# A change to a kernel

A Trainium2 kernel in Tile. Each change is traced through the code before it is run; then its result is given, and at the end why.

## The inputs

From the reference program:

~~~python
D_MODEL = 1024
BATCH = 1
SEQ = 256
DEPTH = 2
CTX_LEN = 256
GRID_W = 64
EPS = 1e-6
F32 = jnp.float32
HY_WIDTH = D_MODEL // 2
HY_ORDER = 2
HY_IN = (HY_ORDER + 1) * HY_WIDTH
HY_SHORT = 3
HY_BANDS = 16
HY_EMB = 2 * HY_BANDS + 1
HY_HIDDEN = 64
HY_DECAY_SLOW = -math.log(1e-2) / 1.5
HY_DECAY_FAST = -math.log(1e-2) / 0.3
HEAD_DIM = 64
N_Q_HEADS = (D_MODEL // 2) // HEAD_DIM
N_KV_HEADS = N_Q_HEADS // 4
Q_PER_KV = N_Q_HEADS // N_KV_HEADS
ATTN_WIDTH = N_Q_HEADS * HEAD_DIM
KV_WIDTH = N_KV_HEADS * HEAD_DIM
IN_EVEN = HY_IN + ATTN_WIDTH + 2 * KV_WIDTH
MIX_EVEN = HY_WIDTH + ATTN_WIDTH
ROPE_THETA = 10000.0
Q_BLOCK = 128
D_FF = 256 * ((8 * D_MODEL // 3 + 255) // 256)
S5_WIDTH = D_MODEL
S5_GROUP = 16
S5_GROUPS = S5_WIDTH // S5_GROUP
S5_STATE = 64
S5_DT_MIN = 1e-3
S5_DT_MAX = 1e-1
N_EXPERTS = 8
TOP_K = 2
D_FF_EXPERT = 7 * D_MODEL // 2
N_EVEN = (DEPTH + 1) // 2
N_ODD = DEPTH // 2
kernel_name = 'hybrid_hyena_gqa_s5_moe_dit'
~~~

The reference program's inputs, by name, type and shape:

~~~text
x: float32 [1, 256, 1024]
c: float32 [1, 1024]
ctx: float32 [1, 256, 1024]
c_ctx: float32 [1024]
ada_w: float32 [2, 1024, 6144]
ada_b: float32 [2, 6144]
norm_mix_pre: float32 [2, 1024]
norm_mix_post: float32 [2, 1024]
norm_ffn_pre: float32 [2, 1024]
norm_ffn_post: float32 [2, 1024]
ev_w_in: float32 [1, 1024, 2304]
ev_hy_conv_w: float32 [1, 3, 1536]
ev_hy_conv_b: float32 [1, 1536]
ev_hy_f_w1: float32 [1, 33, 64]
ev_hy_f_b1: float32 [1, 64]
ev_hy_f_w2: float32 [1, 64, 64]
ev_hy_f_b2: float32 [1, 64]
ev_hy_f_wout: float32 [1, 64, 2048]
ev_hy_freq: float32 [1, 64]
ev_hy_skip: float32 [1, 2, 512]
ev_q_norm: float32 [1, 64]
ev_k_norm: float32 [1, 64]
ev_w_out: float32 [1, 1024, 1024]
ev_ffn_w_gate: float32 [1, 1024, 2816]
ev_ffn_w_up: float32 [1, 1024, 2816]
ev_ffn_w_down: float32 [1, 2816, 1024]
od_w_in: float32 [1, 1024, 1024]
od_s5_lambda_re: float32 [1, 2, 64, 64]
od_s5_lambda_im: float32 [1, 2, 64, 64]
od_s5_log_step: float32 [1, 2, 64]
od_s5_b_re: float32 [1, 2, 64, 64, 16]
od_s5_b_im: float32 [1, 2, 64, 64, 16]
od_s5_c_re: float32 [1, 2, 64, 16, 64]
od_s5_c_im: float32 [1, 2, 64, 16, 64]
od_s5_d: float32 [1, 1024]
od_glu_w_a: float32 [1, 1024, 1024]
od_glu_w_b: float32 [1, 1024, 1024]
od_router: float32 [1, 1024, 8]
od_moe_w_gate: float32 [1, 8, 1024, 3584]
od_moe_w_up: float32 [1, 8, 1024, 3584]
od_moe_w_down: float32 [1, 8, 3584, 1024]
~~~

## The kernel

This version passes the check below. Parts that the changes do not touch are left out, as marked.

~~~python
import math
from contextlib import ExitStack
import numpy as np
import concourse.bass as bass
import concourse.tile as tile
from concourse import mybir
F32 = mybir.dt.float32
F32R = mybir.dt.float32r
BF16 = mybir.dt.bfloat16
I32 = mybir.dt.int32
AF = mybir.ActivationFunctionType
OP = mybir.AluOpType
AX = mybir.AxisListType
PSUM = bass.MemoryType.PSUM
P = 128
D = 1024
KD = D // P
TOK = 512
# ... lines 19 to 21 left out
NE = 8
FFE = 3584
def build(tc, A, out, stages=("s0", "mix0", "ffn0", "mix1", "moe"), dbg=None):
    nc = tc.nc
    V, S, G, T, SY = nc.vector, nc.scalar, nc.gpsimd, nc.tensor, nc.sync
    dbg = dbg or {}
    es = ExitStack()
    def open_pool(st, name, bufs=1, space=None, side=None):
# ... lines 30 to 34 left out
        return st.enter_context(tc.tile_pool(name=name, bufs=bufs, **kw))
# ... lines 36 to 48 left out
    def bank(name, tag="b", n=None):
        return W_["ps"].tile([P, 512], F32, tag=tag, name=name, bufs=n or W_["n"])
    def fbank(name):
        return psf.tile([P, 512], F32, tag="f", name=name, bufs=1)
# ... lines 53 to 69 left out
    ident = cpk[:, 0:128]
    ones = cpk[:, 128:256]
    tri = cpk[:, 256:384]
    iota = cpk[:, 384:512]
# ... lines 74 to 80 left out
    for i, nm in enumerate(("ev_hy_freq", "ev_hy_f_b1", "ev_hy_f_b2")):
# ... lines 82 to 100 left out
    def prow(r, n, src, w=P):
        G.dma_start(rows[r:r + n, 0:w], src)
    def param_cols():
        pc = fbank("pc")
        T.transpose(pc[:, 0:P], rows, ident)
# ... lines 106 to 109 left out
    def raw_tile():
        if W_["first"]:
            return W_["first"].pop(0)()
        W_["ring"].append(W_["ring"].pop(0))
        return W_["ring"][-1]()
    def more_raw(*tiles):
        ts = [lambda t=t: t for t in tiles]
        W_["ring"] += ts
        return ts
    def kload(w2d, k0, c0, n):
        nk = 2048 // n
# ... lines 121 to 126 stand in the diff
        for i in range(2):
            h = W_["p"].tile([P, 1024], F32R, tag="wh", name="wh", bufs=W_["hl"])
            l = W_["p"].tile([P, 1024], F32R, tag="wl", name="wl", bufs=W_["hl"])
            m = min(n - i * 1024, 1024)
            if m <= 0:
                break
            split_to(h[:, 0:m], l[:, 0:m], w[:, i * 1024:i * 1024 + m], eng)
            hl.append((h, l))
        def get(o, n):
            h, l = hl[o // 1024]
            o %= 1024
            return h[:, o:o + n], l[:, o:o + n]
        return get
    def mm3(b, aH, aL, bH, bL, start, stop):
        T.matmul(b, aH, bH, start=start, stop=False)
        T.matmul(b, aL, bH, start=False, stop=False)
        T.matmul(b, aH, bL, start=False, stop=stop)
    def sqrt_table(after):
        d = sm.tile([P, 1], F32, tag="sqt", name="sqt")
        S.activation(d, after, AF.Sqrt, scale=0.0, bias=epsc)
    def split_to(h, l, src, eng=None):
        S.activation(h, src, AF.Copy)
        (eng or V).tensor_tensor(l, src, h.bitcast(F32), op=OP.subtract)
    def rsqrt_(ss, n, inv_n, name, bias=None):
        v = sm.tile([P, n], F32, tag="rv%d" % n, name="rv")
        y = sm.tile([P, n], F32, tag=name, name="ry")
        q = sm.tile([P, n], F32, tag="rq%d" % n, name="rq")
        S.activation(q, ss, AF.Sqrt, scale=inv_n, bias=epsc if bias is None else bias)
        V.tensor_scalar(v, ss, inv_n, EPS if bias is None else bias, OP.mult, OP.add)
        V.reciprocal(y, q)
        V.tensor_tensor(q, y, y, op=OP.mult)
# ... lines 158 to 162 left out
    def ada_pair(layer, p):
# ... lines 164 to 166 left out
        cs = slice(p * 2 * D, (p + 1) * 2 * D)
# ... lines 168 to 185 left out
        V.tensor_tensor(rb, b, rb, op=OP.add)
# ... lines 187 to 201 left out
    def gate_rows(layer, chunk, tp, streams=(0, 1)):
# ... lines 203 to 213 left out
    def prenorm(t, x_, xs, mod, h2, tp, perm=False):
        hH, hL = h2
        s = t // 2
        ss = sm.tile([P, 1], F32, tag="pss", name="pss")
        sq = tp.tile([P, D], BF16, tag="sq", name="sq")
        S.activation(sq, x_, AF.Square, accum_out=ss)
# ... lines 220 to 222 left out
        Gc, sh = mod()
        for kh in range(2):
# ... lines 225 to 241 left out
            if perm:
                o = s * 32 + (t % 2) * 16
                dst = [h[:, ks, :].rearrange("p k (j c) -> p k j c", j=8)[:, :, :, o:o + 16] for h in (hH, hL)]
# ... lines 245 to 248 left out
    def prenorm_all(mod, h2, tp, perm=False):
# ... lines 250 to 254 left out
    def boundary(t, x_, b2, rowg, mod, h2, tp, perm=False, store=None):
# ... lines 256 to 259 left out
        xs = tp.tile([P, D], F32, tag="xs", name="xs", bufs=2)
        yield from prenorm(t, x_, xs, lambda: mod, h2, tp, perm)
    def token_major(hH, hL, W, c0, cb_=None, gets=None):
        bs = [bank("tm") for _ in range(4)]
        for u in range(2):
            get = gets[u] if gets else wsplit(kload(W, 4 * u, c0, 512))
            for t in range(4):
                for kk in range(4):
                    k = 4 * u + kk
                    mm3(bs[t], hH[:, k, t * P:(t + 1) * P], hL[:, k, t * P:(t + 1) * P],
                        *get(kk * 512, 512), k == 0, k == KD - 1)
                if cb_ is not None:
                    cb_()
        return bs
    xd = [tc.dram_tile([4, P, D], F32, name="xd%d" % i) for i in range(3)]
    cur = [None]
    def xload(tp, ts=(0, 1, 2, 3)):
        xr = tp.tile([P, len(ts), D], F32, tag="xr", name="xr")
        for i, t in enumerate(ts):
            S.dma_start(xr[:, i, :], tok_src(t) if cur[0] is None else xd[cur[0]][t])
        return xr
    def xstore(xr, i, ts=(0, 1, 2, 3)):
        for j, t in enumerate(ts):
            SY.dma_start(xd[i][t], xr[:, j, :])
        cur[0] = i
    def postnorm(x_, b2, rowg, tp, ss=None, tmt=None, out_=None, eng=None):
        if ss is None:
            ss = [None, None]
# ... lines 288 to 294 stand in the diff
            tm = tmt() if tmt else tp.tile([P, 512], F32, tag="ptm", name="ptm", bufs=2)
            (eng or V).tensor_tensor(tm, b2[h], rowg[:, h * 512:(h + 1) * 512], op=OP.mult)
            tms.append(tm)
        r = rsqrt_(ss[1], 1, 1.0 / D, "prs", s0)
        for h in range(2):
            cs = slice(h * 512, (h + 1) * 512)
            V.scalar_tensor_tensor(x_[:, cs], tms[h], r, x_[:, cs], OP.mult, OP.add)
            if out_ is not None:
                (SY, S)[h].dma_start(out_[:, cs], x_[:, cs])
    def sumsq(b, tp, tag="psq", n=1):
        ss = sm.tile([P, 1], F32, tag="qss", name="qss", bufs=4)
        sq = tp.tile([P, 512], BF16, tag=tag, name="psq", bufs=n)
        S.activation(sq, b, AF.Square, accum_out=ss)
        return ss
    NG = 64
    dE = tc.dram_tile([P, NG, 256], F32, name="dE")
    dF = tc.dram_tile([P, NG, 256], F32, name="dF")
    dT = tc.dram_tile([P, 8, NG, 16], F32, name="dT")
    dA = tc.dram_tile([P, 5, 2, 2 * NG], F32, name="dA")
    TWO_PI = 2.0 * math.pi
    C1 = float(np.float32(6.28125))
    C2 = float(np.float32(TWO_PI - 6.28125))
    PI_LO = float(np.float32(3.1415925))
# ... lines 318 to 324 left out
    def s5_prep():
        with tc.tile_pool(name="s5c", bufs=1) as pc_, ExitStack() as es5:
            PEt = pc_.tile([P, 3, NG, 8], F32, name="PEt")
            PFt = pc_.tile([P, 3, NG, 8], F32, name="PFt")
            co = pc_.tile([P, 2, NG], F32, name="co")
# ... lines 330 to 332 left out
            def s5_rows(g8):
                gs = slice(g8 * 8, g8 * 8 + 8)
                crow = pc_.tile([P, 2, P], F32, tag="crow", name="crow", bufs=2)
                bb = pc_.tile([P, 2, 8, 16], F32, tag="bb", name="bb", bufs=2)
# ... lines 337 to 343 left out
            with tc.tile_pool(name="s5a", bufs=1) as pa:
# ... lines 345 to 434 left out
            for g8 in range(8):
                gs = slice(g8 * 8, g8 * 8 + 8)
                crow, bb = rows_.pop(g8)
# ... lines 438 to 510 left out
            with tc.tile_pool(name="s5d", bufs=1) as pd:
# ... lines 512 to 535 left out
        V.tensor_tensor(hid(f), b, sg, op=OP.mult)
# ... lines 537 to 539 left out
        get = [wsplit(kload(W, 0, 0, 256)) for W in (Fg, Fu)]
# ... lines 541 to 552 left out
    if "mix0" in stages:
        es0, es1, esB = ExitStack(), ExitStack(), ExitStack()
        open_ps(esB, "psB", 6)
        if True:
# ... lines 557 to 599 left out
                h = fp.tile([P, 256], F32, tag="sh%d" % j, name="sh")
# ... lines 601 to 801 left out
            def conv_spec(src, o):
                Y = lt.tile([P, 4, 512], F32, tag="Y", name="Y")
                cs = slice(o * 512, (o + 1) * 512)
                get = wsplit(src.rearrange("p t c -> p (t c)"), 1024)
# ... lines 806 to 839 left out
            def attn(s, h):
                hh, a = h // 4, h % 4
                nk = 2 if s == 0 else 4
# ... lines 843 to 863 left out
            def attn_pv(s, h, PT):
                hh = h // 4
                nk = 2 if s == 0 else 4
# ... lines 867 to 895 left out
        hq = open_pool(esQ, "hq", side="right")
        op_ = open_pool(esD, "wo")
# ... lines 898 to 903 left out
        for p in range(2):
            ys = {}
            for h in range(2):
                bs = [bank("o", "o", 4) for _ in range(2)]
                for u in range(2):
                    get = wsplit(kload(Wo, 4 * u, h * 512, 512))
# ... lines 910 to 928 left out
    if "ffn0" in stages:
# ... lines 930 to 933 left out
        if "mix0" not in stages:
# ... lines 935 to 940 left out
            hq = open_pool(esQ, "hq", side="right")
# ... lines 942 to 944 left out
        gu = open_pool(es2, "gu")
# ... lines 946 to 952 left out
        for f2 in range(1, NFT // 2):
            sgs = []
            for W in (Fg, Fu):
                get = wsplit(kload(W, 0, f2 * 256, 256))
# ... lines 957 to 977 left out
        for p in range(2):
            xr = xload(dp, (2 * p, 2 * p + 1))
            bs = [[bank("dn", "dn", 4) for _ in range(2)] for t in range(2)]
            for f2 in range(NFT // 2):
                get = wsplit(kload(Fd, 2 * f2, 0, 1024))
                dd = []
                for f in range(2):
                    dH = dp.tile([P, 256], F32R, tag="dH", name="dH", bufs=4)
                    dL = dp.tile([P, 256], F32R, tag="dL", name="dL", bufs=4)
# ... lines 987 to 1008 left out
        if "mix1" in stages:
            od0 = [wsplit(kload(A["od_w_in"][0], 4 * u, 0, 512), eng=G) for u in range(2)]
# ... lines 1011 to 1016 left out
    R_, rr = {}, {}
    def route_operands(tp):
        rt = tp.tile([P, KD, NE], F32, name="rt")
        S.dma_start(rt, A["od_router"][0].rearrange("(k p) e -> p k e", p=P))
        Gr, shr = mod_cols(1, 3, gffn1)
        Rm = cp.tile([P, KD, 32], F32, name="Rm")
        G.memset(Rm, 0.0)
        V.tensor_tensor(Rm[:, :, 0:NE], rt, Gr[:, :, 1:2].to_broadcast([P, KD, NE]), op=OP.mult)
        shB = tp.tile([P, KD, P], F32, tag="ct1", name="shB")
        V.tensor_copy(shB, shr[:, :, 1:2].to_broadcast([P, KD, P]))
        b = fbank("cr")
        for k in range(KD):
            T.matmul(b[:, 0:NE], shB[:, k, :], rt[:, k, :], start=(k == 0), stop=(k == KD - 1))
        crow = cp.tile([P, NE], F32, name="crow")
        V.tensor_copy(crow, b[:, 0:NE])
        R_.update(Rm=Rm, crow=crow, G=Gr[:, :, 1:2], sh=shr[:, :, 1:2])
    def route_setup(mp, tp, hf):
        hfS = hp.tile([P, 2, 2, D], F32R, tag="hH", name="hfS")
        R_.update(tp=tp, hf=hf, hfH=hfS[:, 0], hfL=hfS[:, 1])
# ... lines 1036 to 1042 stand in the diff
        xT = tp.tile([P, KD, P], F32, tag="xT", name="xT", bufs=2)
        for k4 in range(2):
            b = bank("xT", "y", 2)
            for k in range(4):
                T.transpose(b[:, k * P:(k + 1) * P], x_[:, (k4 * 4 + k) * P:(k4 * 4 + k + 1) * P], ident)
            o, i_ = xT[:, k4 * 4:k4 * 4 + 4, :], b.rearrange("p (k t) -> p k t", k=4)
            if k4:
                V.tensor_copy(o, i_)
            else:
                S.activation(o, i_, AF.Copy)
        ss = sm.tile([P, 1], F32, tag="pss", name="pss")
        sq = tp.tile([P, D], BF16, tag="sq", name="sq")
        S.activation(sq, x_, AF.Square, accum_out=ss)
        r = rsqrt_(ss, 1, 1.0 / D, "prs")
        b = bank("lg", "y", 2)
        for kk in range(2):
            for j in range(4):
                k = kk * 4 + j
                T.matmul(b[32 * j:32 * j + 32, 0:P], R_["Rm"][:, k, :], xT[:, k, :], start=(kk == 0), stop=(kk == 1))
        pt = tp.tile([P, P], F32, tag="lgp", name="lgp", bufs=2)
        S.activation(pt, b[:, 0:P], AF.Copy)
        T.matmul(b[:, P:P + NE], pt, psel, start=True, stop=True)
        V.scalar_tensor_tensor(lg[:, t, :], b[:, P:P + NE], r, R_["crow"], OP.mult, OP.add)
        sh3 = [P, NE, NE]
        c1 = tp.tile([P, NE, NE], F32, tag="c1", name="c1", bufs=2)
        c2 = tp.tile([P, NE, NE], F32, tag="c2", name="c2", bufs=2)
        lo = lg[:, t, :].unsqueeze(1).to_broadcast(sh3)
        le = lg[:, t, :].unsqueeze(2).to_broadcast(sh3)
        V.tensor_tensor(c2, lo, le, op=OP.is_equal)
        V.tensor_tensor(c1, lo, le, op=OP.is_gt)
        V.tensor_tensor(c2, c2, R_["tie"], op=OP.mult)
        V.tensor_tensor(c1, c1, c2, op=OP.add)
        V.tensor_reduce(rk[:, t, :], c1, axis=AX.X, op=OP.add)
        V.tensor_scalar(sel[:, t, :], rk[:, t, :], 1.5, None, OP.is_lt)
        b = bank("pos", "y", 2)
        T.matmul(b[:, 0:NE], tri, sel[:, t, :], start=True, stop=(t == 0))
        if t:
            T.matmul(b[:, 0:NE], ones, sel[:, 0, :], start=False, stop=True)
        V.scalar_tensor_tensor(posm[:, t, :], b[:, 0:NE], 1.0, sel[:, t, :], OP.add, OP.mult)
        rr[t] = r
    def route_rows(t, x_):
        for h in range(2):
            cs = slice(h * 512, (h + 1) * 512)
            hf = R_["hf"][:, t, cs]
            S.activation(hf, x_[:, cs], AF.Copy, scale=rr[t])
            split_to(R_["hfH"][:, t, cs], R_["hfL"][:, t, cs], hf, G)
    def route_slots(tp, e2):
# ... lines 1090 to 1101 stand in the diff
            V.tensor_tensor(tq, lg, m[i], op=OP.mult)
            V.tensor_reduce(v[i], tq, axis=AX.X, op=OP.add)
        V.tensor_tensor(v[1], v[1], v[0], op=OP.subtract)
        S.activation(v[1], v[1], AF.Exp)
        V.tensor_scalar(v[0], v[1], 1.0, None, OP.add)
        V.reciprocal(v[0], v[0])
        V.tensor_tensor(v[1], v[1], v[0], op=OP.mult)
# ... lines 1109 to 1127 stand in the diff
            V.tensor_scalar(dst, src, g, sh, OP.mult, OP.add)
        else:
            S.activation(dst, src, AF.Identity, scale=g, bias=sh)
    def hd_tile():
        hds[0] ^= 1
# ... lines 1133 to 1150 stand in the diff
    if "mix1" in stages:
        if "ffn0" not in stages:
            open_ps(es6, "psT", 4)
            fill.append(ada_pair(1, 0))
            fill.append(s5_prep())
            drain()
            Gm, shm = mod_cols(1, 0, gmix[1])
            tp = open_pool(es6, "pn1")
            hq = open_pool(esQ, "hq", side="right")
            h2 = hH, hL = h_tiles(hq)
            prenorm_all(mod_cols(1, 0, gmix[1]), h2, tp, True)
# ... lines 1162 to 1164 left out
        mp = open_pool(es3, "m1")
        ax = mp.tile([P, 5, 2, NG, 2], F32, name="axl")
        some = more_raw(mp.tile([P, 2048], F32, name="rw"))
        S.dma_start(ax.rearrange("p l w g r -> p l w (g r)"), dA)
        U = []
        for h in range(2):
            U.append(mp.tile([P, 32 * 64 + 64], F32, tag="U%d" % h, name="U"))
            G.memset(U[h][:, 32 * 64:], 0.0)
        XS, St = {}, {}
        HG = NG // 2
        def evac(dst, src, act):
            if act:
                S.activation(dst, src, AF.Copy)
            else:
                V.tensor_copy(dst, src)
        def s5_in(h, cb_=None):
            utm = mp.tile([P, HG, 4, 16], F32, tag="utm", name="utm")
            bs = token_major(hH, hL, A["od_w_in"][0], h * 512, cb_, None if h else od0)
            for jp in range(4):
                evac(utm[:, :, jp, :], bs[jp].rearrange("p (g k) -> p g k", g=HG), jp % 2 or h)
            for q in range(4):
                b = bank("ut")
                for w in range(4):
                    gp = q * 4 + w
# ... lines 1189 to 1300 left out
        GLU = ("od_glu_w_b", "od_glu_w_a")
        glb, part = {}, {}
        def glu_part(bs, h, ab, u, start, stop, cb_=None, ts=(0, 1), get=None, eng=None):
            if get is None:
                get = wsplit(kload(A[GLU[ab]][0], 4 * u, h * 512, 512), eng=eng)
# ... lines 1306 to 1344 left out
        def glu_head(h, ab):
            bs = glb[h, ab] = [bank("gl", "gl", 4) for _ in range(2)]
# ... lines 1347 to 1362 left out
        moep = open_pool(esZ, "moe")
# ... lines 1364 to 1371 left out
        def glu_act(h, ab, t):
# ... lines 1373 to 1378 left out
            else:
                V.tensor_tensor(o, o, b, op=OP.mult)
                ssv[t][h] = sumsq(o, gp_)
        for h, ab in ((0, 0), (0, 1)):
            if not h:
                glb[h, ab] = ([fbank("gl"), psa.tile([P, 512], F32, tag="a", name="gl", bufs=1)] if ab else
                              [bank("gl", "y", 2) for _ in range(2)])
# ... lines 1386 to 1388 left out
        get = [wsplit(kload(A[GLU[ab]][0], 4, 512, 512)) for ab in range(2)]
        route_setup(moep, gp_, hf)
        for t in range(2):
            glu_part(glb[1, 0], 1, 0, 1, False, True, None, (t,), get[0])
            glu_act(1, 0, t)
        sqrt_table(ov[1][:, 1, 0:1])
        for t in range(2):
            glu_part(glb[1, 1], 1, 1, 1, False, True, None, (t,), get[1])
            glu_act(1, 1, t)
            if t == 0:
                presplit = moe_first(sp, [gw])
            postnorm(xr[:, t, :], [ov[t][:, 0, :], ov[t][:, 1, :]], gm1, gp_, ssv[t], hd_tile)
            route_tile(t, xr[:, t, :])
            if t == 0:
                presplit()
# ... lines 1404 to 1423 stand in the diff
            modulate(xg[:, k, 0:P], b[:, 0:P], k, True)
        def wdyn(W, k0, c0, n):
            nk = 2048 // n
            w = raw_tile()
            SY.dma_start(w.rearrange("p (k c) -> p k c", k=nk),
                         W[bass.ds(ei, 1), k0 * P:(k0 + nk) * P, c0:c0 + n].rearrange("o (k p) c -> p (o k) c", p=P))
            return w
        yb = [bank("oy", "yb") for _ in range(2)]
# ... lines 1432 to 1438 stand in the diff
                        k = 4 * u + kk
                        T.matmul(b, xg[:, k, 0:P], w[:, kk * 512:(kk + 1) * 512], start=(k == 0), stop=(k == KD - 1))
                bs.append(b)
            hd = hd_tile()
            S.activation(hd, bs[0], AF.Silu)
            V.tensor_tensor(hd, bs[1], hd, op=OP.mult)
# ... lines 1445 to 1451 stand in the diff
                for f2 in range(2):
                    f = 2 * u + f2
                    for h in range(2):
                        cs = slice(f2 * 1024 + h * 512, f2 * 1024 + (h + 1) * 512)
                        T.matmul(yb[h], hT[:, f * P:(f + 1) * P], w[:, cs], start=(c == 0 and f == 0),
                                 stop=(c == NC - 1 and f == 3))
        y = hq.tile([P, D], F32, tag="hL", name="oy")
        for h in range(2):
# ... lines 1460 to 1466 stand in the diff
    if "moe" in stages:
        es4 = ExitStack()
        if "mix1" not in stages:
            prow(40, 8, A["norm_ffn_pre"][1].rearrange("(k p) -> k p", p=P))
            param_cols()
            for c in (1, 2):
                fill.append(ada_pair(1, c))
            drain()
            moep = open_pool(esZ, "moe")
            xr = xload(moep, (2, 3))
            hq = open_pool(esQ, "hq", side="right")
            moe_space()
            sp = hq.tile([P, 2, 2048], F32, tag="hL", name="sp")
            moe_first(sp)()
            open_ps(es6, "psT", 2)
            gp_ = open_pool(es3, "m1g")
            route_operands(gp_)
            route_setup(moep, gp_, sp[:, 1].rearrange("p (t c) -> p t c", t=2))
            for t in range(2):
# ... lines 1486 to 1492 stand in the diff
        es6.close()
        esA.close()
        open_ps(es4, "psX", 2)
        if True:
            m2 = open_pool(es4, "moe2", 2)
            def gather(e2):
                if e2 % 2:
                    xB = hq.tile([P, 2, KD, 256], F32R, tag="hL", name="xB")
                    xH, xL = xB[:, 0], xB[:, 1]
                else:
                    xH = m2.tile([P, KD, 256], F32R, tag="xgH", name="xgH", bufs=1)
# ... lines 1504 to 1510 stand in the diff
                        cs = slice(k * 256, (k + 1) * 256)
                        for i, (src, t) in enumerate(((hfH, 0), (hfH, 1), (hfL, 0), (hfL, 1))):
                            T.matmul(b[:, cs], src[:, t, kc:kc + P], Sel[:, t].rearrange("p e s -> p (e s)"),
                                     start=(i == 0), stop=(i == 3))
                    for k in range(2):
                        cs = slice(k * 256, (k + 1) * 256)
                        modulate(u[:, cs], b[:, cs], k2 * 2 + k, k)
                    ks = slice(k2 * 2, k2 * 2 + 2)
# ... lines 1519 to 1627 stand in the diff
    esZ.close()
    esQ.close()
    esA.close()
    es.close()
def consts():
    L = 256
    f32 = np.float32
    pk = np.zeros((P, 648), f32)
    pk[:, 0:128] = np.eye(P)
    pk[:, 128:256] = 1.0
    pk[:, 256:384] = np.triu(np.ones((P, P)), 1)
    pk[:, 384:512] = np.arange(1, P + 1)[None, :]
# ... lines 1640 to 1645 left out
    pk[:, 512:640] = rp.reshape(2, P, 64).transpose(1, 0, 2).reshape(P, 128)
    e = np.arange(8)
    tie = np.tile((e[None, :] < e[:, None]).astype(f32).reshape(1, 64), (P, 1))
    for j in range(4):
        pk[32 * j + e, 640 + e] = 1.0
# ... lines 1651 to 1672 left out
    d1 = d0.copy()
    d1[0] = 0.0
    dec = np.stack([d0, d1], 1).reshape(2, P, 2, 512).transpose(1, 0, 2, 3).reshape(P, 2048)
    return {"k_pack": pk, "k_tie": tie, "k_dft": dft, "k_z": np.ascontiguousarray(z.T), "k_dec": np.ascontiguousarray(dec)}
_INS = ['x', 'c', 'ctx', 'c_ctx', 'ada_w', 'ada_b', 'norm_mix_pre', 'norm_mix_post', 'norm_ffn_pre',
# ... lines 1678 to 1683 left out
def kernel(**inputs):
# ... lines 1685 to 1688 left out
    src = {name: inputs[name] for name in _INS}
# ... lines 1690 to 1695 left out
    for i, (shape, dtype) in enumerate(_OUTS):
        dt = mybir.dt.from_np(np.dtype(dtype))
        outs.append(nc.dram_tensor(f"out_{i}_dram", shape, dt, kind="ExternalOutput").ap())
# ... lines 1699 to 1703 left out
~~~

## The check

Each version is built for the chip and then run in the instruction-level simulator with its race detector on. The run must end, and the outputs must be finite and agree with the reference within bounds. A version can fail by a data race, a semaphore race, a deadlock, NaN or inf, wrong values, a read of memory that it has not written, or a refusal by the build. The simulator fills memory that was never written with NaN and refuses most reads of bytes that still belong to an earlier tile. Tile gives a tile its slot at its first write; tiles of one tag take their slots in the order in which the code first writes them, while other ready work may be reordered; a deadlock over slots is found when the kernel is built.

## Change 1, to the kernel above

~~~diff
--- before.py
+++ after.py
@@ -121,6 +121,14 @@
         w = raw_tile()
         SY.dma_start(w.rearrange("p (k c) -> p k c", k=nk),
                      w2d[k0 * P:(k0 + nk) * P, c0:c0 + n].rearrange("(k p) c -> p k c", p=P))
+        return w
+    def eload(W, e, k0, c0, n):
+        if isinstance(e, int):
+            return kload(W[e], k0, c0, n)
+        nk = 2048 // n
+        w = raw_tile()
+        SY.dma_start(w.rearrange("p (k c) -> p k c", k=nk),
+                     W[bass.ds(e, 1), k0 * P:(k0 + nk) * P, c0:c0 + n].rearrange("o (k p) c -> p (o k) c", p=P))
         return w
     def wsplit(w, n=2048, eng=None):
         hl = []
@@ -288,7 +296,7 @@
         tms = []
         for h in range(2):
             if ss[h] is None:
-                ss[h] = sumsq(b2[h], tp, *(("mdL", 2) if out_ else ()))
+                ss[h] = sumsq(b2[h], tp, *(("mdL", 1) if out_ else ()))
         s0 = sm.tile([P, 1], F32, tag="qs0", name="qs0")
         V.tensor_scalar(s0, ss[0], 1.0 / D, EPS, OP.mult, OP.add)
         for h in range(2):
@@ -1036,7 +1044,7 @@
         for nm in ("lg", "rk", "sel", "gate", "posm"):
             R_[nm] = mp.tile([P, 2, NE], F32, name=nm)
         R_["cnt"] = mp.tile([P, NE], F32, name="cnt")
-        R_["tie"] = tp.tile([P, NE, NE], F32, name="tie")
+        R_["tie"] = mp.tile([P, NE, NE], F32, name="tie")
         S.dma_start(R_["tie"].rearrange("p a b -> p (a b)"), A["k_tie"])
     def route_tile(t, x_):
         tp, lg, rk, sel, posm = [R_[n] for n in ("tp", "lg", "rk", "sel", "posm")]
@@ -1090,12 +1098,16 @@
         Sel = tp.tile([P, 2, 2, P], F32R, tag="Sel", name="Sel", bufs=1)
         for t in range(2):
             for e in range(2):
-                V.tensor_scalar(Sel[:, t, e, :], iota, R_["posm"][:, t, e2 * 2 + e:e2 * 2 + e + 1], None, OP.is_equal)
+                V.tensor_scalar(Sel[:, t, e, :], iota, place(t, e2 * 2 + e), None, OP.is_equal)
         return Sel
+    def place(t, s):
+        return R_["posm"][:, t, s:s + 1] if s < 2 else R_["posS"][:, t, s - 2:s - 1]
+    def gate_of(t, s):
+        return R_["gate"][:, t, s:s + 1] if s < 2 else R_["gateS"][:, t, s - 2:s - 1]
     def route_gates(tp, m2):
         lg, rk, sel = R_["lg"], R_["rk"], R_["sel"]
         m = [tp.tile([P, 2, NE], F32, name="m%d" % i) for i in range(2)]
-        v = [m2.tile([P, 2, 1], F32, tag="md%s" % "HL"[i], name="v%d" % i) for i in range(2)]
+        v = [m2.tile([P, 2, 1], F32, name="v%d" % i, bufs=1) for i in range(2)]
         tq = tp.tile([P, 2, NE], F32, name="tq")
         for i in range(2):
             V.tensor_scalar(m[i], rk, float(i), None, OP.is_equal)
@@ -1109,19 +1121,54 @@
         for i in range(2):
             V.tensor_tensor(m[i], m[i], v[i].to_broadcast([P, 2, NE]), op=OP.mult)
         V.tensor_tensor(R_["gate"], m[0], m[1], op=OP.add)
-        b = bank("cnt", "x")
+        b = fbank("cnt")
         for t in range(2):
             T.matmul(b[:, 0:NE], ones, sel[:, t, :], start=(t == 0), stop=(t == 1))
         V.tensor_copy(R_["cnt"], b[:, 0:NE])
-    def route_scatter(tp, Sel):
-        SelT = tp.tile([P, 2, 256], F32R, tag="SelT", name="SelT", bufs=1)
-        b = bank("selT", "x")
+    def route_order(tp, m2):
+        n = NE - 2
+        cnt, posm, gate = R_["cnt"], R_["posm"], R_["gate"]
+        sh = [P, n, n]
+        def scr(nm):
+            return m2.tile([P, n, n], F32, name="or" + nm, tag="or" + nm, bufs=1)
+        a, q = scr("H"), scr("L")
+        co = cnt[:, 2:].unsqueeze(1).to_broadcast(sh)
+        ce = cnt[:, 2:].unsqueeze(2).to_broadcast(sh)
+        V.tensor_tensor(q, co, ce, op=OP.is_equal)
+        V.tensor_tensor(a, co, ce, op=OP.is_gt)
+        V.tensor_tensor(q, q, R_["tie"][:, 2:, 2:], op=OP.mult)
+        V.tensor_tensor(a, a, q, op=OP.add)
+        rank = tp.tile([P, n], F32, name="orank")
+        V.tensor_reduce(rank, a, axis=AX.X, op=OP.add)
+        one = tp.tile([P, n, n], F32, name="oone")
+        V.scalar_tensor_tensor(one, rank.unsqueeze(1).to_broadcast(sh), 1.0,
+                               iota[:, 0:n].unsqueeze(2).to_broadcast(sh), OP.add, OP.is_equal)
+        def by_place(dst, src):
+            q = scr("L")
+            V.tensor_tensor(q, one, src.unsqueeze(1).to_broadcast(sh), op=OP.mult)
+            V.tensor_reduce(dst, q, axis=AX.X, op=OP.add)
+        R_["posS"] = tp.tile([P, 2, n], F32, name="posS")
+        R_["gateS"] = tp.tile([P, 2, n], F32, name="gateS")
+        num = tp.tile([P, n], F32, name="onum")
+        numi = tp.tile([P, n], I32, name="onumi")
+        by_place(num, iota[:, 1:1 + n])
+        V.tensor_copy(numi, num)
+        for t in range(2):
+            by_place(R_["posS"][:, t, :], posm[:, t, 2:])
+            by_place(R_["gateS"][:, t, :], gate[:, t, 2:])
+        cap = R_["cap"] = tp.tile([P, NE], F32, name="ocap")
+        G.memset(cap[:, 0:2], float(P))
+        V.tensor_scalar(cap[:, 2:], rank, float(n - 2) - 0.5, -64.0, OP.is_gt, OP.mult)
+        V.tensor_scalar(cap[:, 2:], cap[:, 2:], float(P), None, OP.add)
+        return [nc.values_load(numi[0:1, i:i + 1], engines=[mybir.EngineType.SP], min_val=0, max_val=NE - 1)
+                for i in range(n)]
+    def route_scatter(SelT, Sel):
+        b = fbank("selT")
         for e in range(2):
             for t in range(2):
                 o = e * 256 + t * P
                 T.transpose(b[:, o:o + P], Sel[:, t, e, :].bitcast(F32), ident)
         S.activation(SelT, b.rearrange("p (e t) -> p e t", e=2), AF.Copy)
-        return SelT
     def modulate(dst, src, k, vec):
         g, sh = R_["G"][:, k, :], R_["sh"][:, k, :]
         if vec:
@@ -1133,18 +1180,17 @@
         return apool.tile([P, 512], F32, tag=("adb", "adg")[hds[0]], name="hd")
     def moe_space():
         x1 = hp.tile([P, 2, 2048], F32, tag="hL", name="x1w")
-        mw = moep.tile([P, 2, 2048], F32, name="mw")
-        more_raw(x1[:, 0], x1[:, 1], mw[:, 0], mw[:, 1])
+        more_raw(x1[:, 0], x1[:, 1])
     def moe_first(sp, w0=()):
         r = W_["ring"]
         z = hq.tile([P, 2, 2048], F32, tag="hH", name="zw")
         once = [moep.tile([P, 2048], F32, tag=tag, name="yw") for tag in ("y", "acc")]
         W_["first"] = [lambda t=t: t for t in w0] + r + [lambda t=t: t for t in (*once, sp[:, 0], z[:, 0], z[:, 1], sp[:, 1])]
         r += [lambda: z[:, 0], lambda: z[:, 1]]
-        ws = [kload(A["od_moe_w_gate"][0, 0], 4 * u, 0, 512) for u in range(2)]
+        ws = [kload(A["od_moe_w_gate"][0, 0], 2 * u, 0, 1024) for u in range(2)]
         def split():
             for u in range(2):
-                first[0, u] = wsplit(ws[u], eng=G)
+                first[0, 0, 0, u] = wsplit(ws[u], eng=G)
         return split
     first, hds = {}, [0]
     esZ, es3, es6 = ExitStack(), ExitStack(), ExitStack()
@@ -1404,20 +1450,20 @@
         for t in range(2):
             route_rows(t, xr[:, t, :])
         dump("xm1", xr)
-    def overflow_expert(ei, op_, hq, m2, dP, hfH, hfL, acc, Wg, Wu, Wd, NC):
-        pg = op_.tile([P, 4], F32, name="pg")
-        SY.dma_start(pg, dP[bass.ds(ei, 1)].rearrange("o p c -> p (o c)"))
-        s2 = m2.tile([P, 512], F32R, tag="mdH", name="s2")
+    def overflow_expert(ei, rnd, op_, hq, m2, dP, hfH, hfL, acc, Wg, Wu, Wd, NC):
+        pg = op_.tile([P, 4], F32, tag="pg", name="pg")
+        SY.dma_start(pg, dP[rnd][bass.ds(ei, 1)].rearrange("o p c -> p (o c)"))
+        s2 = m2.tile([P, 512], F32R, tag="mdH", name="s2", bufs=1)
         for t in range(2):
             V.tensor_scalar(s2[:, t * P:(t + 1) * P], iota, pg[:, t:t + 1], None, OP.is_equal)
-        b = bank("os", "x")
+        b = fbank("os")
         for t in range(2):
             T.transpose(b[:, t * P:(t + 1) * P], s2[:, t * P:(t + 1) * P].bitcast(F32), ident)
         s2T = moep.tile([P, 512], F32, tag="Sel", name="s2T", bufs=1)
         V.tensor_copy(s2T[:, 0:256], b[:, 0:256])
         xg = m2.tile([P, KD, 256], F32, tag="xgL", name="xg2", bufs=1)
         for k in range(KD):
-            b = bank("og", "x")
+            b = fbank("og")
             for i, (src, t) in enumerate(((hfH, 0), (hfH, 1), (hfL, 0), (hfL, 1))):
                 T.matmul(b[:, 0:P], src[:, t, k * P:(k + 1) * P], s2[:, t * P:(t + 1) * P],
                          start=(i == 0), stop=(i == 3))
@@ -1432,7 +1478,7 @@
         for c in range(NC):
             bs = []
             for W in (Wg, Wu):
-                b = bank("ogu", "gu")
+                b = bank("ogu", "gu", 4)
                 for u in range(2):
                     w = wdyn(W, 4 * u, c * 512, 512)
                     for kk in range(4):
@@ -1445,7 +1491,7 @@
             b = bank("oht", "mt", 1)
             for f in range(4):
                 T.transpose(b[:, f * P:(f + 1) * P], hd[:, f * P:(f + 1) * P], ident)
-            hT = m2.tile([P, 512], F32, tag="mdL", name="ohT")
+            hT = m2.tile([P, 512], F32, tag="mdL", name="ohT", bufs=1)
             V.tensor_copy(hT, b)
             for u in range(2):
                 w = wdyn(Wd, c * 4 + 2 * u, 0, 1024)
@@ -1460,7 +1506,7 @@
             V.tensor_copy(y[:, h * 512:(h + 1) * 512], yb[h])
         for t in range(2):
             for h in range(2):
-                b = bank("osc", "x")
+                b = fbank("osc")
                 cs = slice(h * 512, (h + 1) * 512)
                 T.matmul(b, s2T[:, t * P:(t + 1) * P], y[:, cs], start=True, stop=True)
                 V.scalar_tensor_tensor(acc[:, t, cs], b, pg[:, 2 + t:3 + t], acc[:, t, cs], OP.mult, OP.add)
@@ -1486,7 +1532,6 @@
                 route_tile(t, xr[:, t, :])
                 route_rows(t, xr[:, t, :])
         Wg, Wu, Wd = A["od_moe_w_gate"][0], A["od_moe_w_up"][0], A["od_moe_w_down"][0]
-        CAP = P
         mp = moep
         hfH, hfL, gate, posm, cnt = [R_[n] for n in ("hfH", "hfL", "gate", "posm", "cnt")]
         es3.close()
@@ -1504,7 +1549,7 @@
                     xL = m2.tile([P, KD, 256], F32R, tag="xgL", name="xgL", bufs=1)
                 Sel = route_slots(mp, e2)
                 for k2 in range(KD // 2):
-                    b = bank("xg", "yb" if e2 == 0 and k2 % 2 else "x")
+                    b = bank("xg", "yb") if e2 == 0 and k2 % 2 else fbank("xg")
                     u = hd_tile()
                     for k in range(2):
                         kc = (k2 * 2 + k) * P
@@ -1519,109 +1564,224 @@
                     u = u.rearrange("p (k s) -> p k s", k=2)
                     S.activation(xH[:, ks, :], u, AF.Copy)
                     V.tensor_tensor(xL[:, ks, :], u, xH[:, ks, :].bitcast(F32), op=OP.subtract)
-                sels[e2] = Sel
+                SelT[e2] = m2.tile([P, 2, 256], F32R, tag="SelT", name="SelT", bufs=2)
+                route_scatter(SelT[e2], Sel)
                 return xH, xL
-            NC = FFE // 512
-            def up_chunk(e, c, xH, xL, so):
+            def gather_pair():
+                Sel = mp.tile([P, 2, P], F32R, tag="Sel", name="SelP", bufs=1)
+                for t in range(2):
+                    for i in range(2):
+                        V.tensor_scalar(Sel[:, t, 64 * i:64 * i + 64], iota[:, 0:64], place(t, PAIR + i), None,
+                                        OP.is_equal)
+                xP = m2.tile([P, KD, P], F32, name="xP", bufs=1)
+                for k4 in range(2):
+                    b = fbank("xp")
+                    for k in range(4):
+                        kc = (k4 * 4 + k) * P
+                        for i, (src, t) in enumerate(((hfH, 0), (hfH, 1), (hfL, 0), (hfL, 1))):
+                            T.matmul(b[:, k * P:(k + 1) * P], src[:, t, kc:kc + P], Sel[:, t, :],
+                                     start=(i == 0), stop=(i == 3))
+                    for k in range(4):
+                        modulate(xP[:, k4 * 4 + k, :], b[:, k * P:(k + 1) * P], k4 * 4 + k, k % 2)
+                b = fbank("selP")
+                for t in range(2):
+                    T.transpose(b[:, t * P:(t + 1) * P], Sel[:, t, :].bitcast(F32), ident)
+                for t in range(2):
+                    T.matmul(b[:, 256:258], Sel[:, t, :].bitcast(F32),
+                             R_["gateS"][:, t, PAIR - 2:PAIR], start=(t == 0), stop=(t == 1))
+                SelT[PAIR] = m2.tile([P, 256], F32R, name="SelTP", bufs=1)
+                S.activation(SelT[PAIR], b[:, 0:256], AF.Copy)
+                gp = m2.tile([P, 1], F32, name="gp", bufs=1)
+                V.tensor_copy(gp[0:64], b[0:64, 256:257])
+                V.tensor_copy(gp[64:128], b[64:128, 257:258])
+                return xP, gp
+            NP = 4
+            def piece(c):
+                return c * 1024, min(1024, FFE - c * 1024)
+            def hidden(bs):
+                hds_ = []
+                for g, u in zip(*bs):
+                    hd = hd_tile()
+                    S.activation(hd, g, AF.Silu)
+                    V.tensor_tensor(hd, u, hd, op=OP.mult)
+                    hds_.append(hd)
+                return hds_
+            def up_big(s, c, xH, xL, so):
+                o, w = piece(c)
+                nh, nk = w // 512, 2048 // w
                 bs = []
                 for i, W in enumerate((Wg, Wu)):
-                    b = bank("mgu", "gu")
-                    for u in range(2):
-                        get = first.pop((i, u), None) or wsplit(kload(W[e], 4 * u, c * 512, 512))
-                        for kk in range(4):
-                            k = 4 * u + kk
-                            mm3(b, xH[:, k, so:so + P], xL[:, k, so:so + P], *get(kk * 512, 512),
-                                k == 0, k == KD - 1)
-                    bs.append(b)
-                hd = hd_tile()
-                S.activation(hd, bs[0], AF.Silu)
-                V.tensor_tensor(hd, bs[1], hd, op=OP.mult)
-                b = bank("mht", "mt", 1)
-                for f in range(4):
-                    T.transpose(b[:, f * P:(f + 1) * P], hd[:, f * P:(f + 1) * P], ident)
-                dH = m2.tile([P, 512], F32R, tag="mdH", name="mdH")
-                dL = m2.tile([P, 512], F32R, tag="mdL", name="mdL")
-                split_to(dH, dL, b)
+                    bb = [bank("mgu", "gu", 4) for _ in range(nh)]
+                    for u in range(KD // nk):
+                        get = first.pop((s, c, i, u), None) or wsplit(eload(W, num[s], nk * u, o, w))
+                        for h in range(nh):
+                            for kk in range(nk):
+                                k = nk * u + kk
+                                mm3(bb[h], xH[:, k, so:so + P], xL[:, k, so:so + P],
+                                    *get(kk * w + h * 512, 512), k == 0, k == KD - 1)
+                    bs.append(bb)
+                return hidden(bs)
+            def up_pair(c, xP):
+                o, w = piece(c)
+                nh, nk = w // 512, 2048 // w
+                bs = []
+                for W in (Wg, Wu):
+                    bb = [bank("pgu", "gu", 4) for _ in range(nh)]
+                    for u in range(KD // nk):
+                        ws = [eload(W, num[PAIR + i], nk * u, o, w) for i in range(2)]
+                        for kk in range(nk):
+                            k = nk * u + kk
+                            for h in range(nh):
+                                for i in range(2):
+                                    r = slice(64 * i, 64 * i + 64)
+                                    T.matmul(bb[h][r], xP[:, k, r], ws[i][:, kk * w + h * 512:kk * w + h * 512 + 512],
+                                             start=(k == 0), stop=(k == KD - 1))
+                    bs.append(bb)
+                return hidden(bs)
+            def turn(hds_, pair):
+                n = 512 * len(hds_)
+                dH = m2.tile([P, 1024], F32 if pair else F32R, tag="mdH", name="hTP" if pair else "mdH", bufs=1)
+                dL = None if pair else m2.tile([P, 1024], F32R, tag="mdL", name="mdL", bufs=1)
+                for j, hd in enumerate(hds_):
+                    b = bank("mht", "mt", 1)
+                    for f in range(4):
+                        T.transpose(b[:, f * P:(f + 1) * P], hd[:, f * P:(f + 1) * P], ident)
+                    cs = slice(j * 512, (j + 1) * 512)
+                    if pair:
+                        S.activation(dH[:, cs], b, AF.Copy)
+                    else:
+                        split_to(dH[:, cs], dL[:, cs], b)
                 return dH, dL
-            def down_chunk(e, c, dH, dL, yb):
-                for u in range(2):
-                    get = wsplit(kload(Wd[e], c * 4 + 2 * u, 0, 1024))
+            def down_big(s, c, dH, dL, yb):
+                o, w = piece(c)
+                for u in range(w // 256):
+                    get = wsplit(eload(Wd, num[s], o // P + 2 * u, 0, 1024))
                     order = [(f2, h) for f2 in range(2) for h in range(2)]
-                    if u and e == NE - 1 and c == NC - 1:
+                    if u == w // 256 - 1 and s == PAIR - 1 and c == NP - 1:
                         order.sort(key=lambda o: o[1])
                     for f2, h in order:
                         f = 2 * u + f2
                         fs = slice(f * P, (f + 1) * P)
                         mm3(yb[h], dH[:, fs], dL[:, fs], *get(f2 * 1024 + h * 512, 512),
-                            c == 0 and f == 0, c == NC - 1 and f == 3)
-            def scatter(acc, e, yH, yL):
+                            c == 0 and f == 0, c == NP - 1 and f == w // P - 1)
+            def down_pair(c, hT, yP):
+                o, w = piece(c)
+                bb = [bank("py", "gu", 4) for _ in range(2)]
+                for u in range(w // 256):
+                    ws = [eload(Wd, num[PAIR + i], o // P + 2 * u, 0, 1024) for i in range(2)]
+                    for f2 in range(2):
+                        f = 2 * u + f2
+                        for h in range(2):
+                            for i in range(2):
+                                T.matmul(bb[h][64 * i:64 * i + 64], hT[:, f * P + 64 * i:f * P + 64 * i + 64],
+                                         ws[i][:, f2 * 1024 + h * 512:f2 * 1024 + (h + 1) * 512],
+                                         start=(f == 0), stop=(f == w // P - 1))
+                for h in range(2):
+                    cs = slice(h * 512, (h + 1) * 512)
+                    if c:
+                        V.tensor_tensor(yP[:, cs], bb[h], yP[:, cs], op=OP.add)
+                    else:
+                        S.activation(yP[:, cs], bb[h], AF.Copy)
+            def scatter(acc, s, yH, yL):
                 for t in range(2):
+                    sT = SelT[PAIR][:, t * P:(t + 1) * P] if s == PAIR else SelT[s // 2][:, s % 2, t * P:(t + 1) * P]
                     for h in range(2):
-                        b = bank("sct", "gu" if t and e == NE - 1 else "x")
+                        b = bank("sct", "gu", 4) if t and s == PAIR - 1 else fbank("sct")
                         cs = slice(h * 512, (h + 1) * 512)
-                        T.matmul(b, SelT[e // 2][:, e % 2, t * P:(t + 1) * P], yH[:, cs], start=True, stop=False)
-                        T.matmul(b, SelT[e // 2][:, e % 2, t * P:(t + 1) * P], yL[:, cs], start=False, stop=True)
-                        V.scalar_tensor_tensor(acc[:, t, cs], b, gate[:, t, e:e + 1], acc[:, t, cs],
-                                               OP.mult, OP.add)
-            def finish(e, yb):
+                        T.matmul(b, sT, yH[:, cs], start=True, stop=False)
+                        T.matmul(b, sT, yL[:, cs], start=False, stop=True)
+                        if s == PAIR:
+                            V.tensor_tensor(acc[:, t, cs], b, acc[:, t, cs], op=OP.add)
+                        else:
+                            V.scalar_tensor_tensor(acc[:, t, cs], b, gate_of(t, s), acc[:, t, cs], OP.mult, OP.add)
+            def finish(s, yb):
                 y = mp.tile([P, 2, D], F32R, tag="y", name="ym")
                 yH, yL = y[:, 0], y[:, 1]
                 for h in range(2):
                     cs = slice(h * 512, (h + 1) * 512)
-                    split_to(yH[:, cs], yL[:, cs], yb[h])
-                return e, yH, yL
-            xs_, sels, SelT = {}, {}, {}
+                    if s == PAIR:
+                        S.activation(yH[:, cs], yb[:, cs], AF.Copy, scale=gp)
+                        V.scalar_tensor_tensor(yL[:, cs], yb[:, cs], gp, yH[:, cs].bitcast(F32), OP.mult, OP.subtract)
+                    else:
+                        split_to(yH[:, cs], yL[:, cs], yb[h])
+                return s, yH, yL
+            PAIR = NE - 2
+            num = [0, 1]
+            xs_, SelT, ybs = {}, {}, {}
             xs_[0] = gather(0)
             dump("lg", R_["lg"])
-            pend, done, ybs = None, None, {}
-            for i in range(NE * NC + 1):
-                e, c = divmod(i, NC)
-                if i < NE * NC:
-                    if c == 0:
-                        ybs[e] = [bank("yb", "yb") for _ in range(2)]
-                    d = up_chunk(e, c, *xs_[e // 2], (e % 2) * P)
-                else:
-                    d = None
-                if done is not None:
-                    scatter(acc, *done)
-                    done = None
+            tasks = [(s, c) for s in range(PAIR) for c in range(NP)]
+            for c, i in zip(range(NP), (2, 8, 14, 20)):
+                tasks.insert(i, (PAIR, c))
+            tasks.append(None)
+            pend, done, yP = None, [], None
+            for i, task in enumerate(tasks):
+                hd_ = None
+                if task is not None:
+                    s, c = task
+                    if s == PAIR:
+                        hd_ = up_pair(c, xP)
+                    else:
+                        if c == 0:
+                            ybs[s] = [bank("yb", "yb") for _ in range(2)]
+                        hd_ = up_big(s, c, *xs_[s // 2], (s % 2) * P)
+                for d in done:
+                    scatter(acc, *d)
+                done = []
                 if pend is not None:
-                    pe_, pc__, pd_ = pend
-                    down_chunk(pe_, pc__, pd_[0], pd_[1], ybs[pe_])
-                    if pc__ == NC - 1:
-                        done = finish(pe_, ybs.pop(pe_))
-                pend = (e, c, d)
-                if i == 2:
+                    (s1, c1), d1 = pend
+                    if s1 == PAIR:
+                        if c1 == 0:
+                            yP = m2.tile([P, D], F32, name="yP", bufs=1)
+                        down_pair(c1, d1[0], yP)
+                        if c1 == NP - 1:
+                            done.append(finish(PAIR, yP))
+                    else:
+                        down_big(s1, c1, *d1, ybs[s1])
+                        if c1 == NP - 1:
+                            done.append(finish(s1, ybs.pop(s1)))
+                pend = (task, turn(hd_, s == PAIR)) if task is not None else None
+                if i == 0:
                     route_gates(mp, m2)
                     dump("gate", gate)
+                    num += route_order(mp, m2)
+                    xP, gp = gather_pair()
+                if i == 1:
                     acc = mp.tile([P, 2, D], F32, tag="acc", name="acc")
                     G.memset(acc, 0.0)
-                if c == 2 and e % 2 == 0 and e < NE:
-                    SelT[e // 2] = route_scatter(m2, sels[e // 2])
-                if c == 4 and e % 2 == 1 and e < NE - 1:
-                    xs_[e // 2 + 1] = gather(e // 2 + 1)
-                if i == NE * NC - 1:
+                if task in ((1, 1), (3, 1)):
+                    xs_[task[0] // 2 + 1] = gather(task[0] // 2 + 1)
+                if task == (PAIR - 1, NP - 1):
                     gfr = m2.tile([P, D], F32, tag="xgH", name="gfr", bufs=1)
                     S.dma_start(gfr, adr[1, 1:2, 5 * D:6 * D].to_broadcast([P, D]))
-            if CAP < 2 * P:
-                mxc = mp.tile([1, 1], F32, name="mxc")
-                mxi = mp.tile([1, 1], I32, name="mxi")
-                V.tensor_reduce(mxc, cnt[0:1, :], axis=AX.X, op=OP.max)
-                V.tensor_copy(mxi, mxc)
-                rv = nc.values_load(mxi[0:1, 0:1], min_val=0, max_val=2 * P)
-                dP = tc.dram_tile([NE, P, 4], F32, name="dP")
-                with tc.tile_pool(name="ovf", bufs=1) as op_:
-                    with tc.If(rv > CAP):
+            done, = done
+            mxo = mp.tile([1, NE], F32, name="mxo")
+            mxc = mp.tile([1, 1], F32, name="mxc")
+            mxi = mp.tile([1, 1], I32, name="mxi")
+            V.tensor_tensor(mxo, cnt[0:1, :], R_["cap"][0:1, :], op=OP.subtract)
+            V.tensor_reduce(mxc, mxo, axis=AX.X, op=OP.max)
+            V.tensor_scalar(mxc, mxc, 0.0, None, OP.max)
+            V.tensor_copy(mxi, mxc)
+            rv = nc.values_load(mxi[0:1, 0:1], min_val=0, max_val=2 * P)
+            dP = [tc.dram_tile([NE, P, 4], F32, name="dP%d" % r) for r in range(2)]
+            with tc.tile_pool(name="ovf", bufs=1) as op_:
+                with tc.If(rv > 0):
+                    for r in range(2):
                         pk = hq.tile([P, NE, 4], F32, tag="hL", name="pk")
-                        V.tensor_scalar(pk[:, :, 0:2], posm.rearrange("p t e -> p e t"), float(-CAP), None, OP.add)
+                        V.tensor_tensor(pk[:, :, 0:2], posm.rearrange("p t e -> p e t"),
+                                        R_["cap"].unsqueeze(2).to_broadcast([P, NE, 2]), op=OP.subtract)
+                        if r:
+                            V.tensor_scalar(pk[:, :, 0:2], pk[:, :, 0:2], float(-P), None, OP.add)
                         V.tensor_copy(pk[:, :, 2:4], gate.rearrange("p t e -> p e t"))
-                        SY.dma_start(dP.rearrange("e p c -> p e c"), pk)
+                        SY.dma_start(dP[r].rearrange("e p c -> p e c"), pk)
+                    for r in range(2):
                         with tc.For_i(0, NE, 1) as ei:
-                            overflow_expert(ei, op_, hq, m2, dP, hfH, hfL, acc, Wg, Wu, Wd, NC)
+                            overflow_expert(ei, r, op_, hq, m2, dP, hfH, hfL, acc, Wg, Wu, Wd, FFE // 512)
             sqrt_table(done[2][:, D - 1:D].bitcast(F32))
             scatter(acc, *done)
+            ptags = ["mdL", "mdH"]
             for t in range(2):
-                tmt = (lambda: m2.tile([P, 512], F32, tag="mdH", name="ptm")) if t else hd_tile
+                tmt = (lambda: m2.tile([P, 512], F32, tag=ptags.pop(), name="ptm", bufs=1)) if t else hd_tile
                 postnorm(xr[:, t, :], [acc[:, t, 0:512], acc[:, t, 512:1024]], gfr, m2, None, tmt,
                          out[0, t * P:(t + 1) * P, :], G if t else V)
         es4.close()
~~~

### Trace

1. Hunks in order.
   - `eload` adds a register-indexed weight load on SP.
   - `postnorm` takes `mdL` with one buffer.
   - `tie` moves to `moep`.
   - `place`/`gate_of` pick `posm`/`gate` or `posS`/`gateS`.
   - `v0`/`v1` get their own tags in `m2`.
   - `cnt` moves to `fbank`, and `route_order` is new.
   - `route_scatter` is handed its target. `mw` is dropped, and `moe_first` loads [256 x 1024] pieces.
   - The overflow gets a round index, `f` banks and `gu` with four.
   - The main loop becomes 24 big tasks plus 4 pair tasks. Caps are per expert, with two overflow rounds, and `ptm` takes its tags from `ptags`.

2. PSUM. Which tags live in `psX`? `yb` 2 (pool count 2), `gu` 4, `mt` 1; `x` no longer appears in the printed lines. That is 7, plus the `f` bank: 8 of 8. The old sum was x 2 + gu 2 + mt 1 + yb 2 + f 1 = 8. Every printed `gu` passes 4 and every `mt` passes 1.

3. Task order. Inserting at 2, 8, 14 and 20 gives i0=(0,0), i1=(0,1), i2=(6,0), i3=(0,2), i4=(0,3), i5=(1,0), i6=(1,1), i8=(6,1), i9=(1,3), i10=(2,0), i16=(3,1), i20=(6,3), i27=(5,3), i28=None. The pair's last down is at i21 and its scatter at i22. At i28 `down_big(5,3)` appends one entry, so `done, = done` unpacks one.

4. `gu` slots. `up_big` with w=1024 takes 2+2 banks and `hidden` reads all four inside the call. Only afterwards does `down_pair` take two `py` banks, read at its end. No bank is held across a request for another.

5. `hd` slots. `hidden` writes up to two tiles, adb and adg, read by `turn` after the previous down. Does anything between them call `hd_tile`? `scatter`, `down_*` and `finish` do not. `gather` calls it after `turn`. `mdH`/`mdL` with one slot: `turn(i)` writes after the down of i-1 has read, in code order. That closes.

6. First-use buffers. `W_["first"]` is gw + ring + (y, acc, sp0, z0, z1, sp1), so the `acc` scratch is load number 3+|r|. Loads: 2 in `moe_first`; i0 needs 8-2=6; i1 needs 8, then `down_big(0,0)` 4: 20 before `G.memset(acc, 0.0)`. The old loop had 16 by then, with a ring two longer. The unseen base ring would have to exceed 15 for trouble, and the old code would then have failed earlier. By i6 far more loads have passed, so `sp` (tag hL) is spent before `xB` is written. `ym` is first written at i5, also after `yw`.

7. Piece indexing. `first[0, 0, 0, u]` holds rows from 2u*128, columns 0:1024; `up_big` pops (s,c,i,u) with nk=2 and the same rows. `get(kk*w + h*512, 512)` reaches offsets 0, 512, 1024, 1536, never crossing a 1024 half. Last piece: o=3072, w=512, nk=4, two loads, one bank. `down_big`: u up to 3, f up to 7; start at c=0, f=0; stop at c=3, f=3 (w//P-1=3). Rows end at 24+3=27, and 28*128=3584.

8. Ranking. `one[p,e]` is `rank[e]+1 == iota[p]`, and iota begins at 1, so place p takes the expert of rank p. `iota[:, 1:7]` is 2..7, the right numbers for columns 2:. `tie[e,o]` is o<e, so ranks are distinct and each row has one 1. `cnt` is written in `route_gates` just before; `tie` now outlives `es3.close()` in `moep`. `posS`/`gateS` are written at i0, with first later reads in `gather_pair` and at i6.

9. Registers. `values_load(numi..., engines=[SP])` is read only by `SY.dma_start`, so the value sits on the issuing engine. The access pattern is that of the existing `wdyn`. `num` is extended at i0; the first dynamic load is at i2. The load depends only on earlier work, so SP's wait has no cycle visible.

10. Pair matmuls. `bb[h][r]` puts M=64 at partitions 0 or 64 of one bank, each with `start=(k == 0)`. Does the second start wipe the first's bits? By the Trainium skill's page on PSUM, the zero region is the bank times the quadrants written, and 0-63 and 64-127 are disjoint quadrants. Both tiles use the same rows, so they are different column tiles, which that page lets share a bank. Operands are `xP` F32 and raw F32 weights; `hT` is F32 in the pair case.

11. `gather_pair`. Slots 1..64 match `iota[:, 0:64]`. Into bank f go two transposes, then the gate product at columns 256:258 whose start clears bits, not data, so the transposed columns stay readable. ACT and DVE then read the same bank; the build's bank tracking orders them. `gp[64:128]` takes column 257, the second expert. Empty slots have gate 0 and finite `yP`, hence add 0.

12. Pair output. c=0 copies into `yP`, later chunks add: one PSUM input, one SBUF. `finish` scales by `gp`, so `scatter` adds without a gate. `y` has one slot: finish(3) at i19 is scattered at i20, finish(PAIR) at i21 is scattered at i22, finish(4) at i24.

13. `SelT` bufs=2: the third tile is written at i16; `SelT[0]` is last read by the scatter of s=1 at i11. `Sel` is transposed inside each gather, so its one slot frees. `xgH`/`xgL` of pair 0 are last read at i9, rewritten at i16; `gfr` follows the last `up_big` at i27.

14. Overflow. `cap` is 128, or 64 where rank>3.5, indexed by expert like `posm`. An expert has at most 256 rows: 64 + two rounds of 128 cover it. Unselected rows give negative places. `pk` in `hL` comes after `xB`; `pg` shares one tag across rounds. The flag is max(cnt-cap), floored at 0, within 0..256.

15. Tail. `ptags.pop()` gives mdH then mdL; both `sumsq` tiles on mdL precede and have no reader. `tms` therefore hold distinct tags, without a cycle.

16. Space. `m2` gains xP 4 KiB, yP 4, SelTP 1, SelT 2 and small tiles; `moep` loses 16 KiB of `mw` and gains under 2. `mdH`/`mdL` keep 4 KiB each. Net shrinkage.

17. Weighing. No fault was found. The riskiest new access is the column-half accumulation of `up_pair`, closed by `bb[h][r]` falling on separate quadrants; next come the register-indexed loads, closed by `engines=[mybir.EngineType.SP]` with `SY.dma_start`. The remaining risk lies in unseen ring and pool lines. The forecast is a pass.

Verdict before the run: it passes the check (chance of passing: 80 in 100).

### Result

The version passed the check. It also gave the right result on a Trainium2 chip.

## Why change 1 passed

A near version deadlocked:

~~~text
DeadlockException: Deadlock detected!
Tile yw_8609 (needed by I-9229, InstDMACopy from kernel.py::122) is waiting for a slot of tag 'acc' of pool 'moe' (bufs=1); all of that tag's slots are held by acc_9167.
Tile Sel_13112 (needed by I-13113, InstTensorScalarPtr from kernel.py::1101) is waiting for a slot of tag 'Sel' (without tag= or offset=, a tile's tag is its name) of pool 'moe' (bufs=1); all of that tag's slots are held by Sel_10687.
If the tiles on a line above must be live at the same time, raise bufs= for their tag or give some of them another tag.
  line 1858, in kernel: with tile.TileContext(nc) as tc:
~~~

From that version to this one:

~~~diff
--- before.py
+++ after.py
@@ -1746,7 +1746,8 @@
                     dump("gate", gate)
                     num += route_order(mp, m2)
+                    xP, gp = gather_pair()
+                if i == 1:
                     acc = mp.tile([P, 2, D], F32, tag="acc", name="acc")
                     G.memset(acc, 0.0)
-                    xP, gp = gather_pair()
                 if task in ((1, 1), (3, 1)):
                     xs_[task[0] // 2 + 1] = gather(task[0] // 2 + 1)
~~~

Slot order on tag `acc` of pool `moe` (bufs=1) is what the near version got wrong. `moe_first` puts a one-shot load buffer `yw` on that tag, and the accumulator reuses it later. Tiles of one tag are first written in code order, so every `kload` up to that `yw` must come before `G.memset(acc, 0.0)`.

The list runs gw, ring, y, acc, so `yw` on `acc` takes load 3 plus the ring's length. By the end of i0 only 8 loads exist: 2 in `moe_first` and 6 in `up_big(0,0)`. With `if i == 1:` there are 20, after 8 more in `up_big(0,1)` and 4 in `down_big(0,0)`.

The near version ran the memset at i0. Its message fits: `yw_8609`, needed by I-9229 (a DMA copy), waits on `acc_9167`. The load needing `yw` comes later than the memset, while `acc` stays live until `postnorm` reads it after the last scatter. So that load's number exceeds 8. The old loop's memset under `if i == 2` came after 16 loads, with a ring two entries longer.

The `Sel` line is likely a consequence, a later gather waiting on an earlier one stuck behind the stalled loads; the message does not name that chain. The deciding rule is Tile's slot rule, shown by the message.

The trace in hindsight. The forecast was right. Step 6 decided it: its 20 loads recount exactly, as do the old loop's 16. It rests on the unseen ring length, bounded by the old kernel passing.

Step 4 is false in "No bank is held across a request for another": `up_big` holds its two gate banks while it requests two up banks, and 2+2 fits `gu`'s four.

Step 17 ranks `up_pair`'s partition halves and the register loads as riskiest and, beyond "unseen ring and pool lines", leaves out the `acc` slot order, which is what the near version broke. The pass settles those two doubts for these inputs, on the chip as well. Step 2's sum rests on `open_ps`, which is left out. Whether the test's inputs reach the overflow branch of step 14 is not shown.

To carry over. When a one-slot tag serves first as scratch for streamed loads and later as a long-lived accumulator, count the loads issued before the accumulator's first write, and recount when loads per iteration, ring length or the iteration of that write changes.
